# A change to a kernel

A Trainium2 kernel in Tile for eight cores. Each change is traced through the code before it is run; then its result is given, and at the end why.

## The inputs

From the reference program:

~~~python
D_MODEL = 1024
BATCH = 1
SEQ = 512
DEPTH = 1
SSM_D_INNER = 1024
SSM_HEAD_DIM = 64
SSM_HEADS = SSM_D_INNER // SSM_HEAD_DIM
SSM_GROUPS = 2
SSM_STATE = 128
SSM_CONV = 4
SSM_CHUNK = 128
SSM_XBC = SSM_D_INNER + 2 * SSM_GROUPS * SSM_STATE
SSM_NORM_EPS = 1e-5
NSA_HEADS = 16
NSA_KV_HEADS = 4
NSA_HEAD_DIM = 64
NSA_Q = NSA_HEADS * NSA_HEAD_DIM
NSA_KV = NSA_KV_HEADS * NSA_HEAD_DIM
CMP_BLOCK = 32
CMP_STRIDE = 16
CMP_HIDDEN = NSA_HEAD_DIM
SLC_BLOCK = 64
SLC_TOP_N = 16
N_LOCAL_BLOCKS = 2
FORCED_SCORE = 1e4
WINDOW = 512
SLC_Q_BLOCK = 16
WIN_Q_BLOCK = 128
ROPE_THETA = 10000.0
D_MIX = SSM_D_INNER + NSA_Q
IN_SPLITS = (SSM_D_INNER, SSM_XBC, SSM_HEADS, NSA_Q, 6 * NSA_KV, 3 * NSA_HEADS)
D_IN_PROJ = 5184
D_FF = 2816
FFN_CONV = 3
NORM_EPS = 1e-6
kernel_name = "hymba_ssd_nsa_convffn_layer"
~~~

The reference program's inputs, by name, type and shape, before any split over the cores:

~~~text
x: bfloat16 [1, 512, 1024]
norm1_g: bfloat16 [1, 1024]
w_in: bfloat16 [1, 1024, 5184]
ssm_conv_w: bfloat16 [1, 4, 1536]
ssm_conv_b: bfloat16 [1, 1536]
ssm_dt_bias: bfloat16 [1, 16]
ssm_a_log: bfloat16 [1, 16]
ssm_d: bfloat16 [1, 16]
ssm_norm_g: bfloat16 [1, 1024]
cmp_k_pos: bfloat16 [1, 32, 64]
cmp_k_w1: bfloat16 [1, 2048, 64]
cmp_k_b1: bfloat16 [1, 64]
cmp_k_w2: bfloat16 [1, 64, 64]
cmp_v_pos: bfloat16 [1, 32, 64]
cmp_v_w1: bfloat16 [1, 2048, 64]
cmp_v_b1: bfloat16 [1, 64]
cmp_v_w2: bfloat16 [1, 64, 64]
attn_norm_g: bfloat16 [1, 1024]
w_out: bfloat16 [1, 2048, 1024]
norm2_g: bfloat16 [1, 1024]
ffn_w_up: bfloat16 [1, 1024, 5632]
ffn_conv_w: bfloat16 [1, 3, 5632]
ffn_conv_b: bfloat16 [1, 5632]
ffn_w_down: bfloat16 [1, 2816, 1024]
final_norm_g: bfloat16 [1024]
~~~

## The kernel

This version passes the check below. Parts that the changes do not touch are left out, as marked.

~~~python
import numpy as np
import ml_dtypes
import concourse.bass as bass
from concourse import mybir
from concourse.libnrt import PhysicalAddress, get_dma_mask_from_physical, logical_to_physical_core_id
F = mybir.dt.float32
B = mybir.dt.bfloat16
ALU = mybir.AluOpType
ACTF = mybir.ActivationFunctionType
AX = mybir.AxisListType
ds = bass.ds
NEG = -1e30
def input_shard_spec():
    return {}
def _consts():
    bf = ml_dtypes.bfloat16
    i = np.arange(128)
    ident = np.eye(128)
    R = np.zeros((128, 128))
    for m in range(128):
        if m % 64 < 32:
            R[m + 32, m] = -1.0
        else:
            R[m - 32, m] = 1.0
    sel_s = np.zeros((128, 128))
    sel_w = np.zeros((128, 128))
    for m in range(128):
        sel_s[m % 64, m] = 1.0
        sel_w[64 + m % 64, m] = 1.0
    triu = (i[:, None] <= i[None, :]).astype(np.float64)
    maskT = np.where(i[:, None] <= i[None, :], 0.0, NEG)
    maskN = np.where(i[:, None] >= i[None, :], 0.0, NEG)
    ones = np.ones((128, 128))
    t = np.arange(512)
    n = np.arange(128)
    mcT = np.where((n[:, None] < 31) & (n[:, None] * 16 + 31 <= t[None, :]), 0.0, NEG)
    mcN = mcT[:32, :].T.reshape(4, 128, 32).transpose(1, 0, 2).reshape(128, 128)
    valid = np.ones((128, 128))
    valid[:31, :] = 0.0
    big = np.concatenate([triu, maskT, maskN, mcN, mcT, valid[:, :8]], axis=1).astype(bf)
    rope = np.concatenate([R, sel_s, R @ sel_s, sel_w, R @ sel_w], axis=1).astype(bf)
    inv = 1.0 / (10000.0 ** (np.arange(0, 64, 2) / 64.0))
    ang = t[None, :] * inv[:, None]
    cs = np.concatenate([np.tile(np.cos(ang), (4, 1)), np.tile(np.sin(ang), (4, 1))], axis=1).astype(bf)
    return ident.astype(bf), big, cs, rope
def kernel(tc, ins, outs):
    nc = tc.nc
    out = outs[0]
    PE, ACT, DVE, POOL, SP = nc.tensor, nc.scalar, nc.vector, nc.gpsimd, nc.sync
    pid = nc.partition_id()
    gid = pid // 4
    kvh = pid // 2
    identnp, bignp, csnp, ropenp = _consts()
    ident_d = nc.inline_tensor(identnp, name="c_ident")
    big_d = nc.inline_tensor(bignp, name="c_big")
    cs_d = nc.inline_tensor(csnp, name="c_cs")
    rope_d = nc.inline_tensor(ropenp, name="c_rope")
    with tc.sbuf_pool(name="sb", bufs=1) as sb, tc.psum_pool(name="psp", bufs=1) as pp, \
            tc.sbuf_pool(name="wk", bufs=2) as wk, \
            tc.manual_schedule():
        def ps1(name="ps1", dt=F, shape=None):
            return pp.tile(shape or [128, 512], dt, tag="ps1", bufs=4, name=name)
        def ps2(name="ps2", dt=F, shape=None):
            return pp.tile(shape or [128, 1024], dt, tag="ps2", bufs=2, name=name)
        def rsq(o, i_, n, e):
            ACT.activation(o, i_, ACTF.Sqrt, scale=1.0 / n, bias=epst[0:o.shape[0], e:e + 1])
            DVE.reciprocal(o, o)
        epst = sb.tile([128, 2], F, name="epst")
        DVE.memset(epst[:, 0:1], 1e-6)
        DVE.memset(epst[:, 1:2], 1e-5)
        junk = sb.tile([128, 1], F, name="junk")
        def preload(fn):
            ACT.activation(junk[:], epst[:, 0:1], fn)
        h2a = [sb.tile([128, 8, 256], B, name=f"h2a{i}") for i in range(2)]
        r2a = sb.tile([128, 8, 64], F, name="r2a")
        yr = [sb.tile([128, 8, 64], B, name=f"yr{i}") for i in range(2)]
        ur = [sb.tile([128, 8, 64], B, name=f"ur{i}") for i in range(3)]
        ones_b = sb.tile([128, 128], B, name="ones_b")
        DVE.memset(ones_b[:], 1.0)
        cs_ = sb.tile([128, 512], B, name="cs_")
        DVE.memset(cs_[64:128, :], 0.0)
        hs = sb.tile([128, 128], B, name="hs")
        DVE.memset(hs[:], 0.0)
        mpad = sb.tile([128, 3, 128], B, name="mpad")
        DVE.memset(mpad[:], 0.0)
        vca = sb.tile([128, 65], B, name="vca")
        DVE.memset(vca[:], 1.0)
        xpads = []
        for j in range(4):
            xp = sb.tile([128, 516], B, name=f"xpad{j}")
            DVE.memset(xp[:, 0:3], 0.0)
            xpads.append(xp)
        ident = sb.tile([128, 128], B, name="ident")
        prA = sb.tile([8, 128], B, name="prA")
        ACT.dma_start(out=prA[:], in_=ins["norm1_g"][0].rearrange("(a b) -> a b", b=128))
        prow = sb.tile([32, 128], B, name="prow")
        DVE.memset(prow[:], 0.0)
        preload(ACTF.Sqrt)
        cw = ins["ssm_conv_w"][0]
        cb = ins["ssm_conv_b"][0].unsqueeze(0)
        pl = [(prow[0:4, :], cw[:, ds(pid * 128, 128)]), (prow[12:13, :], cb[:, ds(pid * 128, 128)])]
        for j, off in ((1, gid * 128 + 1024), (2, gid * 128 + 1280)):
            pl.append((prow[4 * j:4 * j + 4, :], cw[:, ds(off, 128)]))
            pl.append((prow[12 + j:13 + j, :], cb[:, ds(off, 128)]))
        POOL.dma_start(out=prow[15:16, 0:64], in_=ins["cmp_k_b1"][0].unsqueeze(0))
        POOL.dma_start(out=prow[15:16, 64:128], in_=ins["cmp_v_b1"][0].unsqueeze(0))
        xt4 = sb.tile([128, 4, 1024], B, name="xt4", tag="A8")
        xt = [xt4[:, i, :] for i in range(4)]
        xn4 = sb.tile([128, 4, 1024], B, name="xn4", tag="B8")
        for i in range(4):
            if i == 1:
                SP.dma_start(out=ident[:], in_=ident_d[:, :])
            SP.dma_start(out=xt[i], in_=ins["x"][0, i * 128:(i + 1) * 128, :])
        wT = sb.tile([128, 8, 896], B, name="wT", tag="WT")
        wN = sb.tile([128, 8, 136], B, name="wN")
        win = ins["w_in"][0].rearrange("(k p) c -> p k c", p=128)
        def wload(dst, c0, off, n):
            SP.dma_start(out=dst[:, :, c0:c0 + n], in_=win[:, :, ds(off, n)])
        w2 = sb.tile([128, 192], B, name="w2")
        DVE.memset(w2[:], 0.0)
        prow2 = sb.tile([32, 128], B, name="prow2")
        pf = sb.tile([8, 352], B, name="pf")
        fw = ins["ffn_conv_w"][0]
        fb = ins["ffn_conv_b"][0].unsqueeze(0)
        for n, (c0, off) in enumerate(((0, pid * 128 + 1024), (128, gid * 128 + 2048), (256, gid * 128 + 2304), (384, pid * 128))):
            wload(wT, c0, off, 128)
            for o_, i_ in pl[2 * n:2 * n + 2]:
                SP.dma_start(out=o_, in_=i_)
        wload(wT, 512, pid * 128 + 2576, 128)
        cs = sb.tile([128, 1024], B, name="cs", tag="CSY")
        SP.dma_start(out=cs[:], in_=cs_d[:, :])
        wload(wT, 640, kvh * 64 + 3600 + 512, 64)
        wload(wT, 704, kvh * 64 + 3600 + 1024, 64)
        ropec = sb.tile([128, 640], B, name="ropec")
        SP.dma_start(out=ropec[:], in_=rope_d[:, :])
        wload(wT, 768, kvh * 64 + 3600, 64)
        wload(wT, 832, kvh * 64 + 3600 + 256, 64)
        SP.dma_start(out=w2[0:64, 0:64], in_=ins["cmp_k_w2"][0])
        wload(wN, 0, kvh * 64 + 3600 + 768, 64)
        SP.dma_start(out=w2[0:64, 64:128], in_=ins["cmp_k_w2"][0])
        wload(wN, 64, kvh * 64 + 3600 + 1280, 64)
        smallbc = sb.tile([128, 6], B, name="smallbc")
        for j, nm in enumerate(("ssm_dt_bias", "ssm_a_log", "ssm_d")):
            POOL.dma_start(out=smallbc[:, 2 * j:2 * j + 2],
                           in_=ins[nm][0].unsqueeze(0)[:, ds(pid * 2, 2)].to_broadcast([128, 2]))
        wload(wN, 128, pid * 2 + 2560, 2)
        wload(wN, 130, pid * 6 + 5136, 6)
        big = sb.tile([128, bignp.shape[1]], B, name="big")
        SP.dma_start(out=big[:], in_=big_d[:, :])
        SP.dma_start(out=w2[64:128, 128:192], in_=ins["cmp_v_w2"][0])
        pg = [(ins[nm][0] if nm != "final_norm_g" else ins[nm]).rearrange("(a b) -> a b", b=128)
              for nm in ("norm2_g", "ssm_norm_g", "attn_norm_g", "final_norm_g")]
        for j in range(3):
            SP.dma_start(out=prow2[8 * j:8 * j + 8, :], in_=pg[j])
        Rm, selsI, selsR, selwI, selwR = [ropec[:, k * 128:(k + 1) * 128] for k in range(5)]
        triu, maskT, maskN, mcN = [big[:, k * 128:(k + 1) * 128] for k in range(4)]
        mcT = big[:, 512:1024]
        valid = big[:, 1024:1025]
        pcA = sb.tile([128, 8], F, name="pcA")
        pwm = ps1("pwm")
        def warm(p, n):
            for _ in range(n):
                PE.matmul(p, lhsT=ones_b[:], rhs=ones_b[:], start=True, stop=True)
        warm(pwm[:, 0:128], 22)
        pt = ps2("pt", B, [128, 1024])
        PE.transpose(pt[:, 0:8], prA[:, :], ident[0:8, 0:8])
        DVE.tensor_copy(pcA[:], pt[:, 0:8])
        hT = [sb.tile([128, 4, 512], B, name=f"hT{i}") for i in range(2)]
        ss = sb.tile([128, 4], F, name="ss")
        rs = sb.tile([128, 4], F, name="rs")
        phs = [[ps1(f"php{a}{b}", B, [128, 4, 256]) for b in range(2)] for a in range(2)]
        def n1_tr(i):
            for k in range(8):
                PE.transpose(phs[i // 2][k // 4][:, k % 4, (i % 2) * 128:(i % 2) * 128 + 128], xt[i][:, k * 128:(k + 1) * 128], ident[:])
        def n1_ev(a):
            sl = slice(a * 256, (a + 1) * 256)
            for k in range(8):
                b = k // 4
                if k < 4:
                    DVE.tensor_scalar(out=hT[0][:, k, sl], in0=phs[a][b][:, k % 4, :], scalar1=pcA[:, k:k + 1], scalar2=None, op0=ALU.mult)
                else:
                    ACT.activation(hT[1][:, k - 4, sl], phs[a][b][:, k % 4, :], ACTF.Copy, scale=pcA[:, k:k + 1])
# ... lines 183 to 189 left out
        DVE.tensor_tensor_reduce(out=xn4[:, 1, :], in0=xt[1], in1=xt[1], scale=1.0, scalar=0.0,
                                 op0=ALU.mult, op1=ALU.add, accum_out=ss[:, 1:2])
        DVE.tensor_tensor_reduce(out=xn4[:, 2, :], in0=xt[2], in1=xt[2], scale=1.0, scalar=0.0,
                                 op0=ALU.mult, op1=ALU.add, accum_out=ss[:, 2:3])
# ... lines 194 to 196 left out
        rsh = sb.tile([128, 4], B, name="rsh")
        rsl = sb.tile([128, 4], B, name="rsl")
        DVE.tensor_copy(rsh[:], rs[:])
        DVE.tensor_tensor(rsl[:], rs[:], rsh[:], ALU.subtract)
        w1 = sb.tile([128, 32, 128], B, name="w1", tag="w1")
        POOL.memset(w1[0:64, :, 64:128], 0.0)
        POOL.memset(w1[64:128, :, 0:64], 0.0)
        xo = sb.tile([128, 1024], B, name="xo")
        POOL.memset(xo[64:128, :], 0.0)
        vaug = sb.tile([128, 4, 2, 65], B, name="vaug")
        POOL.memset(vaug[:], 1.0)
        trf = sb.tile([128, 256], F, name="trf")
        POOL.memset(trf[:, 128:256], 1.0)
        posr = sb.tile([32, 128], B, name="posr")
        SP.dma_start(out=posr[:, 0:64], in_=ins["cmp_k_pos"][0])
        SP.dma_start(out=posr[:, 64:128], in_=ins["cmp_v_pos"][0])
        SP.dma_start(out=w1[0:64, :, 0:64], in_=ins["cmp_k_w1"][0].rearrange("(j d) h -> d j h", d=64))
        SP.dma_start(out=prow2[24:32, :], in_=pg[3])
        SP.dma_start(out=pf[0:3, :], in_=fw[:, ds(pid * 352, 352)])
        SP.dma_start(out=w1[64:128, :, 64:128], in_=ins["cmp_v_w1"][0].rearrange("(j d) h -> d j h", d=64))
        SP.dma_start(out=pf[3:4, :], in_=fb[:, ds(pid * 352, 352)])
        SP.dma_start(out=pf[4:7, :], in_=fw[:, ds(pid * 352 + 2816, 352)])
        SP.dma_start(out=pf[7:8, :], in_=fb[:, ds(pid * 352 + 2816, 352)])
        wo = sb.tile([128, 16, 1024], B, name="wo")
        wov = ins["w_out"][0].rearrange("(k p) c -> p k c", p=128)
        for j in (2, 3, 0, 1):
            SP.dma_start(out=wo[:, 4 * j:4 * j + 4, :], in_=wov[:, 4 * j:4 * j + 4, :])
        SP.dma_start(out=xo[0:64, :], in_=ins["x"][0, ds(pid * 64, 64), :])
        wu = sb.tile([128, 8, 2, 352], B, name="wu")
        wuv = ins["ffn_w_up"][0].rearrange("(k p) c -> p k c", p=128)
        for j in range(2):
            SP.dma_start(out=wu[:, :, j, :], in_=wuv[:, :, ds(pid * 352 + j * 2816, 352)])
        wd = [sb.tile([128, 8, 1024], B, name=f"wd{i}", tag=("WD0", "WD1", "WT")[i]) for i in range(3)]
        wdv = ins["ffn_w_down"][0].rearrange("(r q) c -> q r c", q=352)
        def wdload(n0, n1, gate=True):
            for n in range(n0, n1):
                i, q = n // 4, n % 4
                w = min(128, 352 - 128 * i)
                if gate:
                    DVE.memset(wd[i][0:w, 2 * q, 0:1], 0.0)
                SP.dma_start(out=wd[i][0:w, 2 * q:2 * q + 2, :], in_=wdv[128 * i:128 * i + w, 2 * q:2 * q + 2, :])
        wdload(0, 2, False)
        def projT(c0, name, p=None):
            p = ps1(name) if p is None else p
            for k in range(8):
                PE.matmul(p[:], lhsT=wT[:, k, c0:c0 + 128], rhs=hT[k // 4][:, k % 4, :], start=(k == 0), stop=(k == 7))
            return p
        cosT = sb.tile([128, 512], F, name="cosT", tag="TMT")
        sinT = sb.tile([128, 512], F, name="sinT", tag="TCE")
        def rope_in(p, nm):
            xc = sb.tile([128, 512], B, name=f"xc_{nm}", tag=f"xc_{nm}")
            xs_ = sb.tile([128, 512], B, name=f"xs_{nm}", tag=f"xs_{nm}")
            DVE.tensor_tensor(xc[:], p[:], cosT[:], ALU.mult)
            DVE.tensor_tensor(xs_[:], p[:], sinT[:], ALU.mult)
            return xc, xs_
        def rope_mm(xc, xs_, I, R, dst):
            p = ps1("rp")
            PE.matmul(p[:], lhsT=I, rhs=xc[:], start=True, stop=False)
            PE.matmul(p[:], lhsT=R, rhs=xs_[:], start=False, stop=True)
            ACT.copy(dst, p[:])
        qT = sb.tile([128, 512], B, name="qT", tag="qT")
        kd = [sb.tile([128, 512], B, name=f"kd{j}", tag=f"kd{j}") for j in range(2)]
        kvc = sb.tile([128, 512], B, name="kvc", tag="kvc")
        xbc = [sb.tile([128, 512], B, name=f"xbc{j}", tag=f"xbc{j}") for j in range(3)]
        pc = sb.tile([128, 32], F, name="pc")
        cacc = sb.tile([128, 4, 512], F, name="cacc", tag="A8")
        cac2 = sb.tile([128, 4, 512], F, name="cac2", tag="B8")
        def conv_a(j):
            a_, c_ = cacc[:, j, :], cac2[:, j, :]
            xp = xpads[j]
            ACT.activation(a_, xp[:, 3:515], ACTF.Identity, scale=pc[:, 4 * j + 3:4 * j + 4], bias=pc[:, 12 + j:13 + j])
            ACT.activation(c_, xp[:, 1:513], ACTF.Copy, scale=pc[:, 4 * j + 1:4 * j + 2])
        def conv_d(j):
            a_, c_ = cacc[:, j, :], cac2[:, j, :]
            xp = xpads[j]
            DVE.scalar_tensor_tensor(out=a_, in0=xp[:, 2:514], scalar=pc[:, 4 * j + 2:4 * j + 3], in1=a_, op0=ALU.mult, op1=ALU.add)
            DVE.scalar_tensor_tensor(out=c_, in0=xp[:, 0:512], scalar=pc[:, 4 * j:4 * j + 1], in1=c_, op0=ALU.mult, op1=ALU.add)
            POOL.tensor_tensor(a_, a_, c_, ALU.add)
        def conv_s(j):
            ACT.activation(xbc[j][:], cacc[:, j, :], ACTF.Silu)
        m_a = sb.tile([128, 3, 8], F, name="m_a")
        def snat(ty, i):
            L = 128 * (i + 1)
            psn = ps2("psn", F, [128, 2, 512])
            for h in range(2):
                hp = slice(64 * h, 64 * h + 64)
                PE.matmul(psn[:, h, 0:L], lhsT=qT[hp, i * 128:(i + 1) * 128], rhs=kd[ty][hp, 0:L], start=True, stop=False)
            for h in range(2):
                PE.matmul(psn[:, h, i * 128:L], lhsT=ident[:], rhs=maskN, start=False, stop=True)
            return psn
        def snat2(i):
            L = 128 * (i + 1)
            psn = ps2("psn2", F, [128, 2, 2, 256])
            for ty in range(2):
                for h in range(2):
                    hp = slice(64 * h, 64 * h + 64)
                    PE.matmul(psn[:, h, ty, 0:L], lhsT=qT[hp, i * 128:(i + 1) * 128], rhs=kd[ty][hp, 0:L], start=(ty == 0), stop=False, skip_group_check=True)
            for ty in range(2):
                for h in range(2):
                    PE.matmul(psn[:, h, ty, i * 128:L], lhsT=ident[:], rhs=maskN, start=False, stop=(ty == 1), skip_group_check=True)
            DVE.tensor_reduce(out=m_a[:, 0:2, 2 * i:2 * i + 2].rearrange("p t h -> p h t"), in_=psn[:, :, :, 0:L], axis=AX.X, op=ALU.max)
        def smax(ty, i, psn):
            DVE.tensor_reduce(out=m_a[:, ty, 2 * i:2 * i + 2], in_=psn[:, :, 0:128 * (i + 1)], axis=AX.X, op=ALU.max)
        p = projT(0, "p_xs")
        pB_ = projT(128, "p_B", ps2("p_B")[:, 0:512])
        prs = ps1("prs")
        for i in range(4):
            PE.matmul(prs[:, i * 128:(i + 1) * 128], lhsT=rsh[:, i:i + 1].to_broadcast([128, 128]), rhs=ident[:], start=True, stop=False)
            PE.matmul(prs[:, i * 128:(i + 1) * 128], lhsT=rsl[:, i:i + 1].to_broadcast([128, 128]), rhs=ident[:], start=False, stop=True)
        rsT = sb.tile([128, 512], F, name="rsT", tag="TEA")
        ACT.copy(rsT[:], prs[:])
        preload(ACTF.Silu)
        DVE.tensor_tensor(xpads[0][:, 3:515], p[:], rsT[:], ALU.mult)
        pt = ps1("pt1", B, [128, 1024])
        PE.transpose(pt[:, 0:32], prow[:, :], ident[0:32, 0:32])
        DVE.tensor_copy(pc[:], pt[:, 0:32])
        conv_a(0)
# ... lines 314 to 321 left out
        sz = sb.tile([128, 512], B, name="sz", tag="sz")
        conv_a(2)
        POOL.tensor_tensor(cosT[:], cs[:, 0:512], rsT[:], ALU.mult)
        POOL.tensor_tensor(sinT[:], cs[:, 512:1024], rsT[:], ALU.mult)
        pq_ = projT(512, "p_q")
        DVE.tensor_tensor(sz[:], p[:], rsT[:], ALU.mult)
# ... lines 328 to 338 left out
        dtg = sb.tile([128, 4, 8], F, name="dtg")
        DVE.tensor_tensor(dtg[:], pn[:, :, 128:136], rs[:].unsqueeze(2).to_broadcast([128, 4, 8]), ALU.mult)
        dtb = sb.tile([128, 6], F, name="dtb")
        DVE.tensor_copy(dtb[:], smallbc[:])
        dtr = sb.tile([128, 4, 2], F, name="dtr")
        DVE.tensor_tensor(dtr[:], dtg[:, :, 0:2], dtb[:, 0:2].unsqueeze(1).to_broadcast([128, 4, 2]), ALU.add)
        dt_ = sb.tile([128, 4, 2], F, name="dt_")
        rope_mm(qc, qs, ident[:], Rm, qT[:])
        ACT.activation(dt_[:], dtr[:], ACTF.Softplus)
        preload(ACTF.Exp)
        p = projT(768, "p_c")
        pc2 = sb.tile([128, 32], F, name="pc2")
        pt2 = ps1("pt2", B, [128, 1024])
        PE.transpose(pt2[:, 0:32], prow2[:, :], ident[0:32, 0:32])
        for i in range(3):
            w = min(128, 352 - 128 * i)
            PE.transpose(pt2[0:w, 32 + 8 * i:40 + 8 * i], pf[:, 128 * i:128 * i + w], ident[0:8, 0:8])
        PE.transpose(pt2[:, 64:96], posr[:, :], ident[0:32, 0:32])
        DVE.tensor_copy(pc2[:], pt2[:, 0:32])
        posT = sb.tile([128, 32], B, name="posT")
        DVE.tensor_copy(posT[:], pt2[:, 64:96])
        pcf = sb.tile([128, 24], F, name="pcf")
        DVE.tensor_copy(pcf[:, 0:16], pt2[:, 32:48])
        DVE.tensor_copy(pcf[0:96, 16:24], pt2[0:96, 48:56])
        def fold(lo, hi, eng=None):
            for k in range(lo, hi):
                if eng is ACT:
                    ACT.activation(wo[:, k, :], wo[:, k, :], ACTF.Copy, scale=pc2[:, 8 + k:9 + k])
                else:
                    (eng or DVE).tensor_scalar(out=wo[:, k, :], in0=wo[:, k, :], scalar1=pc2[:, 8 + k:9 + k], scalar2=None, op0=ALU.mult)
        POOL.tensor_copy(trf[:, 0:128], triu)
        fold(8, 9, POOL)
        cc_ = sb.tile([128, 512], B, name="cc_", tag="cc_")
# ... lines 372 to 377 left out
        for c in range(3):
            PE.transpose(px[:, 1, c * 128:(c + 1) * 128], xbc[1][:, c * 128:(c + 1) * 128], ident[:])
        rope_mm(kc_, ks_, selsI, selsR, kd[0][:])
        rope_mm(kc_, ks_, selwI, selwR, kd[1][:])
        ah = sb.tile([128, 2], F, name="ah")
        ACT.activation(ah[:], dtb[:, 2:4], ACTF.Exp)
        ge = sb.tile([128, 4, 6], F, name="ge")
        ACT.activation(ge[:], dtg[:, :, 2:8], ACTF.Exp, scale=-1.0)
        bn = sb.tile([128, 384], B, name="bn")
        ACT.copy(bn[:], px[:, 1, 0:384])
        for i in range(4):
            ACT.activation(vaug[:, i, :, 0:64], pn[:, i, 0:128].rearrange("p (t d) -> p t d", t=2), ACTF.Copy, scale=rs[:, i:i + 1])
        da = sb.tile([128, 4, 2], F, name="da")
        da2 = da[:].rearrange("p c h -> p (c h)")
        DVE.scalar_tensor_tensor(out=da[:], in0=dt_[:], scalar=-1.0, in1=ah[:].unsqueeze(1).to_broadcast([128, 4, 2]), op0=ALU.mult, op1=ALU.mult)
        dah = sb.tile([128, 8], B, name="dah")
        DVE.tensor_copy(dah[:], da2)
        dal = sb.tile([128, 8], B, name="dal")
        DVE.tensor_tensor(dal[:], da2, dah[:], ALU.subtract)
        xdt = sb.tile([128, 8, 64], B, name="xdt")
        xw = sb.tile([128, 8, 64], B, name="xw")
        pxv = px[:, 0, :].rearrange("p (c d) -> p c d", d=64)
        DVE.tensor_tensor(xdt[:], pxv, dt_[:].rearrange("p c h -> p (c h)").unsqueeze(2).to_broadcast([128, 8, 64]), ALU.mult)
        snat2(0)
        pa = ps1("pa")
        PE.matmul(pa[:, 0:8], lhsT=trf[:, 0:128], rhs=da2, start=True, stop=True)
        PE.matmul(pa[:, 8:16], lhsT=trf[:, 128:256], rhs=da2, start=True, stop=True)
        rope_mm(cc_, cs_, ident[:], Rm, kvc[:])
        acs = sb.tile([128, 24], F, name="acs")
        DVE.tensor_scalar(out=acs[:, 0:8], in0=pa[:, 0:8], scalar1=-1.0, scalar2=None, op0=ALU.mult)
        DVE.tensor_tensor(acs[:, 8:16], pa[:, 8:16], acs[:, 0:8], ALU.add)
        DVE.tensor_copy(acs[:, 16:24], pa[:, 8:16])
        edc = sb.tile([128, 16], F, name="edc")
# ... lines 411 to 413 left out
        EA = sb.tile([128, 1024], B, name="EA", tag="TEA")
        pA = []
        for q in range(2):
            pA.append(ps1(f"pA{q}"))
            for j in range(4):
                sl = slice(j * 128, (j + 1) * 128)
                jj = 4 * q + j
                PE.matmul(pA[q][:, sl], lhsT=dah[:, jj:jj + 1].to_broadcast([128, 128]), rhs=triu, start=(j == 0), stop=False, skip_group_check=True)
                PE.matmul(pA[q][:, sl], lhsT=dal[:, jj:jj + 1].to_broadcast([128, 128]), rhs=triu, start=False, stop=(j == 3), skip_group_check=True)
            ACT.activation(EA[:, 512 * q:512 * q + 512], pA[q][:], ACTF.Exp)
        s1 = snat(0, 3)
        POOL.tensor_tensor(xw[:], xdt[:], edc[:, 0:8].unsqueeze(2).to_broadcast([128, 8, 64]), ALU.mult)
        CE = sb.tile([128, 4, 2, 128], B, name="CE", tag="CE")
        POOL.tensor_tensor(CE[:], EA[:].rearrange("p (c h l) -> p c h l", c=4, h=2),
                           xbc[2][:].rearrange("p (c l) -> p c l", c=4).unsqueeze(2).to_broadcast([128, 4, 2, 128]), ALU.mult)
        fold(9, 11, POOL)
        seg = sb.tile([128, 1024], B, name="seg", tag="Tseg")
        for q in range(2):
            for j in range(4):
                PE.matmul(pA[q][:, j * 128:(j + 1) * 128], lhsT=ident[:], rhs=maskT, start=False, stop=(j == 3), skip_group_check=True)
            for j in range(4):
                jj = 4 * q + j
                ACT.activation(seg[:, jj * 128:(jj + 1) * 128], pA[q][:, j * 128:(j + 1) * 128], ACTF.Exp, bias=acs[:, jj:jj + 1])
        mTs = [sb.tile([128, 128], B, name=f"mTs{t}") for t in range(3)]
        def mneg(ty):
            DVE.tensor_scalar(out=mpad[:, ty, 0:8], in0=m_a[:, ty, :], scalar1=-1.0, scalar2=None, op0=ALU.mult)
        def mtp(ty):
            p = ps1("pmT", B, [128, 1024])
            PE.transpose(p[:, 0:128], mpad[:, ty, :], ident[:])
            return p
        def mcp(ty, p):
            DVE.tensor_copy(mTs[ty][:], p[:, 0:128])
        smax(0, 3, s1)
        mneg(0)
        s0 = snat(1, 2)
# ... lines 449 to 453 left out
        mcp(0, p_m)
        s1 = snat(1, 3)
        PT = [sb.tile([128, 4, 2, 512], B, name=f"PT{ty}", tag="AB"[ty] + "8") for ty in range(2)]
        def st(ty, kt):
            q0 = kt * 128
            n = 512 - q0
            pS = ps2("pS", F, [128, 2, 512])
            for h in range(2):
                hp = slice(64 * h, 64 * h + 64)
                PE.matmul(pS[:, h, 0:n], lhsT=kd[ty][hp, q0:q0 + 128], rhs=qT[hp, q0:512], start=True, stop=False)
            for h in range(2):
                PE.matmul(pS[:, h, 0:128], lhsT=ident[:], rhs=maskT, start=False, stop=False)
                for i in range(kt, 4):
                    PE.matmul(pS[:, h, (i - kt) * 128:(i - kt + 1) * 128], lhsT=ident[:, 2 * i + h:2 * i + h + 1].to_broadcast([128, 128]),
                              rhs=mTs[ty][:], start=False, stop=(i == 3))
            ACT.activation(PT[ty][:, kt, :, q0:512], pS[:, :, 0:n], ACTF.Exp, scale=0.125)
        fold(12, 13, ACT)
        st(0, 0)
        smax(1, 3, s1)
        mneg(1)
        for j in range(32):
            PE.matmul(ph[:, 32:63], lhsT=w1[:, j, :], rhs=kvc[:, j:j + 481:16], start=(j == 0), stop=(j == 31))
        p_m = mtp(1)
        hb = sb.tile([128, 1], F, name="hb")
        DVE.tensor_tensor(hb[:], ph[:, 0:1], pc[:, 15:16], ALU.add)
        hu = sb.tile([128, 31], F, name="hu")
        DVE.tensor_scalar(out=hu[:], in0=ph[:, 32:63], scalar1=hb[:], scalar2=None, op0=ALU.add)
        he = sb.tile([128, 31], F, name="he")
        ACT.activation(he[:], hu[:], ACTF.Exp, scale=-1.0)
# ... lines 483 to 489 left out
        for c in range(4):
            sl = slice(c * 128, (c + 1) * 128)
            PE.matmul(pcb[:, sl], lhsT=xbc[1][:, sl], rhs=xbc[2][:, sl], start=True, stop=True)
        DVE.tensor_scalar(out=he[:], in0=he[:], scalar1=1.0, scalar2=None, op0=ALU.add)
        DVE.reciprocal(he[:], he[:])
        DVE.tensor_tensor(hs[:, 0:31], hu[:], he[:], ALU.mult)
        st(0, 2)
        prv = sb.tile([128, 3, 128], B, name="prv")
        DVE.tensor_copy(prv[:, 0, :], pst[:, 0:128])
        for c in (1, 2):
            for h in range(2):
                hs_ = slice(h * 64, h * 64 + 64)
                DVE.scalar_tensor_tensor(out=prv[:, c, hs_], in0=prv[:, c - 1, hs_], scalar=edc[:, 8 + 2 * c + h:9 + 2 * c + h],
                                         in1=pst[:, c * 128 + h * 64:c * 128 + h * 64 + 64], op0=ALU.mult, op1=ALU.add)
# ... lines 504 to 506 left out
        kcT = sb.tile([128, 128], B, name="kcT")
        DVE.tensor_copy(kcT[:], pk2[:, 0:128])
        DVE.tensor_copy(vca[:, 0:64], pk2[:, 128:192])
        st(0, 3)
        fold(13, 14, ACT)
        st(1, 0)
        MT = sb.tile([128, 4, 2, 128], B, name="MT", tag="TMT")
        DVE.tensor_tensor(MT[:], seg[:].rearrange("p (c h l) -> p c h l", c=4, h=2),
                          pcb[:].rearrange("p (c l) -> p c l", c=4).unsqueeze(2).to_broadcast([128, 4, 2, 128]), ALU.mult)
        dcol = sb.tile([128, 1], F, name="dcol")
        DVE.tensor_copy(dcol[0:64, :], dtb[0:64, 4:5])
        DVE.tensor_copy(dcol[64:128, :], dtb[64:128, 5:6])
        pz = ps2("pcn", F, [128, 2, 512])
        for h in range(2):
            hp = slice(64 * h, 64 * h + 64)
            for i in range(4):
                PE.matmul(pz[:, h, i * 32:(i + 1) * 32], lhsT=qT[hp, i * 128:(i + 1) * 128], rhs=kcT[hp, 0:32], start=(i == 0), stop=False, skip_group_check=True)
        for h in range(2):
            PE.matmul(pz[:, h, 0:128], lhsT=ident[:], rhs=mcN, start=False, stop=True, skip_group_check=True)
        DVE.tensor_reduce(out=m_a[:, 2, :].rearrange("p (i h) -> p h i", h=2),
                          in_=pz[:, :, 0:128].rearrange("p h (i n) -> p h i n", n=32), axis=AX.X, op=ALU.max)
        mneg(2)
        py = ps1("py")
        for c in range(4):
            for h in range(2):
                o_ = py[64 * h:64 * h + 64, c * 128:(c + 1) * 128]
                PE.matmul(o_, lhsT=xdt[:, 2 * c + h, :], rhs=MT[:, c, h, :], start=True, stop=(c == 0))
                if c > 0:
                    PE.matmul(o_, lhsT=prv[:, c - 1, h * 64:h * 64 + 64], rhs=CE[:, c, h, :], start=False, stop=True)
        p_m = mtp(2)
        ysend = [sb.tile([128, 8, 64], B, name=f"ysend{b}") for b in range(2)]
        yt = sb.tile([128, 512], F, name="yt", tag="CSY")
        DVE.scalar_tensor_tensor(out=yt[:], in0=xbc[0][:], scalar=dcol[:], in1=py[:], op0=ALU.mult, op1=ALU.add)
# ... lines 540 to 542 left out
        dfc = sb.tile([128, 3, 128], B, name="dfc", tag="DC")
        for t in range(3):
            POOL.tensor_scalar(out=dfc[0:96, t, 0:96], in0=ident[0:96, 0:96], scalar1=pcf[0:96, 20 + t:21 + t], scalar2=None, op0=ALU.mult)
        dgf = sb.tile([128, 8, 128], B, name="dgf")
        fin = [h2a[j][:, :, :] for j in range(2)]
        with tc.collective(replica_groups=[list(range(8))], sems=10,
                           shared_outs=[yr[0][:], yr[1][:], h2a[0][:], h2a[1][:], r2a[:], ur[0][:], ur[1][:], ur[2][:]]) as cc:
            def xchg(k, o, i_, **kw):
                inc = cc.remote_dma_broadcast_einops(o, i_, remote_sem=cc.sems[k], **kw)
                cc.wait_inc(cc.sems[k], inc, acquire=[o])
            xchg(0, yr[0][:], ysend[0][:], rearrange="R p S f -> S p R f")
            gate = sb.tile([128, 4, 2, 3], F, name="gate")
            gv = gate[:].rearrange("p i h t -> p i (h t)")
            DVE.tensor_scalar(out=gv, in0=ge[:], scalar1=1.0, scalar2=None, op0=ALU.add)
            DVE.reciprocal(gv, gv)
            vld = sb.tile([128, 1], F, name="vld")
            DVE.tensor_copy(vld[:], valid)
            for h in range(2):
                DVE.tensor_scalar(out=gate[:, 0, h, 0:1], in0=gate[:, 0, h, 0:1], scalar1=vld[:], scalar2=None, op0=ALU.mult)
            fold(11, 12)
            PTc = sb.tile([128, 2, 512], B, name="PTc")
            pS = ps2("pSc", F, [128, 2, 512])
            for h in range(2):
                hp = slice(64 * h, 64 * h + 64)
                PE.matmul(pS[:, h, :], lhsT=kcT[hp, :], rhs=qT[hp, :], start=True, stop=False)
            for h in range(2):
                PE.matmul(pS[:, h, :], lhsT=ident[:], rhs=mcT, start=False, stop=False)
                for i in range(4):
                    PE.matmul(pS[:, h, i * 128:(i + 1) * 128], lhsT=ident[:, 2 * i + h:2 * i + h + 1].to_broadcast([128, 128]),
                              rhs=mTs[2][:], start=False, stop=(i == 3))
            ACT.activation(PTc[:], pS[:], ACTF.Exp, scale=0.125)
            def pv(i):
                po = ps1("po", F, [128, 2, 3, 65])
                isl = slice(i * 128, (i + 1) * 128)
                for h in range(2):
                    PE.matmul(po[:, h, 0, :], lhsT=PTc[:, h, isl], rhs=vca[:], start=True, stop=True)
                    for ty in range(2):
                        for kt in range(i + 1):
                            PE.matmul(po[:, h, 1 + ty, :], lhsT=PT[ty][:, kt, h, isl], rhs=vaug[:, kt, ty, :], start=(kt == 0), stop=(kt == i))
                coef = wk.tile([128, 2, 3], F, name="coef")
                DVE.reciprocal(coef[:], po[:, :, :, 64])
                DVE.tensor_tensor(coef[:], gate[:, i, :, :], coef[:], ALU.mult)
                tmp = wk.tile([128, 3, 2, 64], B, name="tmpo")
                DVE.tensor_tensor(tmp[:].rearrange("p t h d -> p h t d"), po[:, :, :, 0:64],
                                  coef[:].unsqueeze(3).to_broadcast([128, 2, 3, 64]), ALU.mult)
                return tmp
            def po2(i, tmp):
                isl = slice(i * 128, (i + 1) * 128)
                for ty in range(3):
                    PE.matmul(poT[:, isl], lhsT=tmp[:, ty, :, :].rearrange("p h d -> p (h d)"), rhs=ident[:], start=(ty == 0), stop=(ty == 2))
                ACT.copy(ysend[1][:, 2 * i:2 * i + 2, :], poT[:, isl].rearrange("p (s t) -> p s t", t=64))
            poT = ps1("poT")
            sq = sb.tile([128, 8, 64], B, name="sq", tag="sq")
            yg = sb.tile([128, 8, 64], B, name="yg")
            ygn = [sb.tile([128, 4, 64], B, name=f"ygn{g}") for g in range(2)]
            rr = sb.tile([128, 3, 64], F, name="rr")
            st(1, 2)
            DVE.tensor_tensor(sq[:], yr[0][:], yr[0][:], ALU.mult)
            POOL.tensor_tensor(yg[:], yr[0][:], pc2[:, 8:16].unsqueeze(2).to_broadcast([128, 8, 64]), ALU.mult)
            wdload(2, 5)
            t0 = pv(0)
# ... lines 604 to 607 left out
            for m in range(8):
                PE.matmul(pxv_[:, m, :], lhsT=xo[:, m * 128:(m + 1) * 128], rhs=ident[:, 0:64], start=(m == 0), stop=False, skip_group_check=True)
            pqv = pxa[:, 1, 0:128]
            for g in range(2):
# ... lines 612 to 624 left out
            for g in range(2):
                if g:
                    DVE.reciprocal(rr[:, 1, :], rr[:, 1, :])
                DVE.tensor_tensor(ygn[g][:], yg[:, 4 * g:4 * g + 4, :], rr[:, g, :].unsqueeze(1).to_broadcast([128, 4, 64]), ALU.mult)
            for g in range(2):
                for m in range(8):
                    for r in range(4):
                        PE.matmul(pxv_[:, m, :], lhsT=wo[:, 4 * g + r, m * 128:(m + 1) * 128], rhs=ygn[g][:, r, :], start=False, stop=(g == 1 and m == 7 and r == 3), skip_group_check=True)
            sqn = sb.tile([128, 8, 64], B, name="sqn")
            DVE.tensor_tensor(sqn[:], yr[1][:], yr[1][:], ALU.mult)
            wdload(5, 7)
            pxb = [ps1(f"pxb{j}", F, [128, 4, 64]) for j in range(2)]
            x1 = sb.tile([128, 8, 64], F, name="x1", tag="TMT")
            h2s = [sb.tile([128, 4, 64], B, name=f"h2s{j}") for j in range(2)]
            sq2 = sb.tile([128, 512], B, name="sq2", tag="cc_")
            def omm(m):
                for r in range(8):
                    PE.matmul(pxb[m // 4][:, m % 4, :], lhsT=wo[:, 8 + r, m * 128:(m + 1) * 128], rhs=yr[1][:, r, :],
                              start=(m % 4 == 0 and r == 0), stop=(m % 4 == 3 and r == 7), skip_group_check=True)
# ... lines 644 to 666 left out
            r2 = sb.tile([128, 64], F, name="r2")
# ... lines 668 to 674 left out
            us = [sb.tile([128, 512], B, name=f"us{i}", tag=("xc_q", "xs_q", "xc_k")[i]) for i in range(3)]
            DVE.memset(us[2][96:128, :], 0.0)
            upad = [xp[:, 1:515] for xp in xpads]
            pups = {}
            def up(i, j, half):
                w = min(128, 352 - 128 * i)
                if half == 0:
                    pups[i, j] = ps1("pup")
                p = pups[i, j]
                for k in range(4):
                    PE.matmul(p[0:w, :], lhsT=wu[:, 4 * half + k, j, 128 * i:128 * i + w], rhs=h2v[half][:, :, k, :],
                              start=(half == 0 and k == 0), stop=(half == 1 and k == 3))
            def uev(i, j, u_):
                w = min(128, 352 - 128 * i)
                DVE.tensor_tensor(u_[0:w, 2:514], pups[i, j][0:w, :], r2v[0:w, :], ALU.mult)
            def glu(i, g_, v_, bias):
                w = min(128, 352 - 128 * i)
                sg = sb.tile([128, 512], B, name=f"sg{i}", tag=("qT", "kd0", "kd1")[i])
                ACT.activation(sg[0:w, :], g_, ACTF.Silu, bias=bias)
                return sg
            def vc_a(i, j, u_):
                w = min(128, 352 - 128 * i)
                c = [pcf[0:w, i * 8 + j * 4 + t:i * 8 + j * 4 + t + 1] for t in range(4)]
                ta, tb, td = [sb.tile([128, 512], B, name=f"ct{i}{j}{n}", tag=g) for n, g in enumerate((("xbc0", "xbc1", "xbc2"), ("kvc", "cc_", "xs_k"))[j])]
                ACT.activation(ta[0:w, :], u_[0:w, 2:514], ACTF.Identity, scale=c[2], bias=c[3])
                ACT.activation(tb[0:w, :], u_[0:w, 1:513], ACTF.Copy, scale=c[1])
                DVE.tensor_scalar(out=td[0:w, :], in0=u_[0:w, 0:512], scalar1=c[0], scalar2=None, op0=ALU.mult)
                return ta, tb, td, w
            def vc_d(t):
                ta, tb, td, w = t
                DVE.tensor_tensor(td[0:w, :], td[0:w, :], ta[0:w, :], ALU.add)
                DVE.tensor_tensor(td[0:w, :], td[0:w, :], tb[0:w, :], ALU.add)
                return td[0:w, :]
            def usend(i):
                xchg(5 + i, ur[i][:], us[i][:].rearrange("p (s t) -> p s t", t=64), rearrange="R p S f -> S p R f")
            def pconv(n, i, u_):
                w = min(128, 352 - 128 * i)
                p2 = ps1("pfc")
                for t in range(3):
                    PE.matmul(p2[0:w, :], lhsT=dfc[0:w, n * 3 + t, 0:w], rhs=u_[0:w, t:t + 512], start=(t == 0), stop=(t == 2))
                return p2
            def vcomb(i, v, sg):
                DVE.tensor_tensor(us[i][:], v, sg[:], ALU.mult)
                usend(i)
            def comb(i, p2, sg):
                w = min(128, 352 - 128 * i)
                DVE.scalar_tensor_tensor(out=us[i][0:w, :], in0=p2[0:w, :], scalar=pcf[0:w, i * 8 + 7:i * 8 + 8],
                                         in1=sg[0:w, :], op0=ALU.add, op1=ALU.mult)
                usend(i)
# ... lines 724 to 750 left out
            def down(i, lo, hi):
                w = min(128, 352 - 128 * i)
                for m in range(lo, hi):
                    for r in range(8):
                        PE.matmul(pd[m // 4][:, m % 4, :], lhsT=wd[i][0:w, r, m * 128:(m + 1) * 128], rhs=ur[i][0:w, r, :],
                                  start=(i == 0 and m % 4 == 0 and r == 0), stop=(i == 2 and r == 7), skip_group_check=True)
# ... lines 757 to 763 left out
            x2 = [sb.tile([128, 4, 64], B, name=f"x2{h}") for h in range(2)]
            sq3 = [sb.tile([128, 4, 64], B, name=f"sq3{h}") for h in range(2)]
# ... lines 766 to 777 left out
            r3 = sb.tile([128, 1], F, name="r3")
            rsq(r3[:], pf3[:], 1024, 0)
            osb = [sb.tile([128, 256], B, name=f"osb{j}") for j in range(2)]
# ... lines 781 to 799 left out
~~~

## The check

Each version is built for the chip and then run in the instruction-level simulator with its race detector on. The run must end, and the outputs must be finite and agree with the reference within bounds. A version can fail by a data race, a semaphore race, a deadlock, NaN or inf, wrong values, a read of memory that it has not written, or a refusal by the build. The simulator fills memory that was never written with NaN and refuses most reads of bytes that still belong to an earlier tile. Tile gives a tile its slot at its first write; tiles of one tag take their slots in the order in which the code first writes them, while other ready work may be reordered; a deadlock over slots is found when the kernel is built.

## Change 1, to the kernel above

~~~diff
--- before.py
+++ after.py
@@ -275,14 +275,20 @@
         def conv_s(j):
             ACT.activation(xbc[j][:], cacc[:, j, :], ACTF.Silu)
         m_a = sb.tile([128, 3, 8], F, name="m_a")
+        def padd(d0, d1, m, stop):
+            for n, (d, hp) in enumerate(((d0, 0), (d1, 64), (d1, 0), (d0, 64))):
+                PE.matmul(d, lhsT=ident[hp:hp + 64, :], rhs=m[hp:hp + 64, :], start=False, stop=stop, skip_group_check=True)
+        def pshift(d, h, i, mt, stop):
+            c = 64 * h + 2 * i + h
+            PE.matmul(d, lhsT=ident[64 * h:64 * h + 64, c:c + 1].to_broadcast([64, 128]), rhs=mt[64 * h:64 * h + 64, :],
+                      start=False, stop=stop, skip_group_check=True)
         def snat(ty, i):
             L = 128 * (i + 1)
             psn = ps2("psn", F, [128, 2, 512])
             for h in range(2):
                 hp = slice(64 * h, 64 * h + 64)
-                PE.matmul(psn[:, h, 0:L], lhsT=qT[hp, i * 128:(i + 1) * 128], rhs=kd[ty][hp, 0:L], start=True, stop=False)
-            for h in range(2):
-                PE.matmul(psn[:, h, i * 128:L], lhsT=ident[:], rhs=maskN, start=False, stop=True)
+                PE.matmul(psn[:, h, 0:L], lhsT=qT[hp, i * 128:(i + 1) * 128], rhs=kd[ty][hp, 0:L], start=True, stop=False, skip_group_check=True)
+            padd(psn[:, 0, i * 128:L], psn[:, 1, i * 128:L], maskN, True)
             return psn
         def snat2(i):
             L = 128 * (i + 1)
@@ -292,8 +298,7 @@
                     hp = slice(64 * h, 64 * h + 64)
                     PE.matmul(psn[:, h, ty, 0:L], lhsT=qT[hp, i * 128:(i + 1) * 128], rhs=kd[ty][hp, 0:L], start=(ty == 0), stop=False, skip_group_check=True)
             for ty in range(2):
-                for h in range(2):
-                    PE.matmul(psn[:, h, ty, i * 128:L], lhsT=ident[:], rhs=maskN, start=False, stop=(ty == 1), skip_group_check=True)
+                padd(psn[:, 0, ty, i * 128:L], psn[:, 1, ty, i * 128:L], maskN, ty == 1)
             DVE.tensor_reduce(out=m_a[:, 0:2, 2 * i:2 * i + 2].rearrange("p t h -> p h t"), in_=psn[:, :, :, 0:L], axis=AX.X, op=ALU.max)
         def smax(ty, i, psn):
             DVE.tensor_reduce(out=m_a[:, ty, 2 * i:2 * i + 2], in_=psn[:, :, 0:128 * (i + 1)], axis=AX.X, op=ALU.max)
@@ -436,7 +441,8 @@
                 ACT.activation(seg[:, jj * 128:(jj + 1) * 128], pA[q][:, j * 128:(j + 1) * 128], ACTF.Exp, bias=acs[:, jj:jj + 1])
         mTs = [sb.tile([128, 128], B, name=f"mTs{t}") for t in range(3)]
         def mneg(ty):
-            DVE.tensor_scalar(out=mpad[:, ty, 0:8], in0=m_a[:, ty, :], scalar1=-1.0, scalar2=None, op0=ALU.mult)
+            DVE.tensor_scalar(out=mpad[:, ty, :].rearrange("p (a b) -> p a b", b=64)[:, :, 0:8],
+                              in0=m_a[:, ty, :].unsqueeze(1).to_broadcast([128, 2, 8]), scalar1=-1.0, scalar2=None, op0=ALU.mult)
         def mtp(ty):
             p = ps1("pmT", B, [128, 1024])
             PE.transpose(p[:, 0:128], mpad[:, ty, :], ident[:])
@@ -460,12 +466,11 @@
             pS = ps2("pS", F, [128, 2, 512])
             for h in range(2):
                 hp = slice(64 * h, 64 * h + 64)
-                PE.matmul(pS[:, h, 0:n], lhsT=kd[ty][hp, q0:q0 + 128], rhs=qT[hp, q0:512], start=True, stop=False)
-            for h in range(2):
-                PE.matmul(pS[:, h, 0:128], lhsT=ident[:], rhs=maskT, start=False, stop=False)
-                for i in range(kt, 4):
-                    PE.matmul(pS[:, h, (i - kt) * 128:(i - kt + 1) * 128], lhsT=ident[:, 2 * i + h:2 * i + h + 1].to_broadcast([128, 128]),
-                              rhs=mTs[ty][:], start=False, stop=(i == 3))
+                PE.matmul(pS[:, h, 0:n], lhsT=kd[ty][hp, q0:q0 + 128], rhs=qT[hp, q0:512], start=True, stop=False, skip_group_check=True)
+            padd(pS[:, 0, 0:128], pS[:, 1, 0:128], maskT, False)
+            for i in range(kt, 4):
+                for h in range(2):
+                    pshift(pS[:, h, (i - kt) * 128:(i - kt + 1) * 128], h, i, mTs[ty], i == 3)
             ACT.activation(PT[ty][:, kt, :, q0:512], pS[:, :, 0:n], ACTF.Exp, scale=0.125)
         fold(12, 13, ACT)
         st(0, 0)
@@ -517,12 +522,11 @@
         DVE.tensor_copy(dcol[0:64, :], dtb[0:64, 4:5])
         DVE.tensor_copy(dcol[64:128, :], dtb[64:128, 5:6])
         pz = ps2("pcn", F, [128, 2, 512])
-        for h in range(2):
-            hp = slice(64 * h, 64 * h + 64)
-            for i in range(4):
+        for i in range(4):
+            for h in range(2):
+                hp = slice(64 * h, 64 * h + 64)
                 PE.matmul(pz[:, h, i * 32:(i + 1) * 32], lhsT=qT[hp, i * 128:(i + 1) * 128], rhs=kcT[hp, 0:32], start=(i == 0), stop=False, skip_group_check=True)
-        for h in range(2):
-            PE.matmul(pz[:, h, 0:128], lhsT=ident[:], rhs=mcN, start=False, stop=True, skip_group_check=True)
+        padd(pz[:, 0, 0:128], pz[:, 1, 0:128], mcN, True)
         DVE.tensor_reduce(out=m_a[:, 2, :].rearrange("p (i h) -> p h i", h=2),
                           in_=pz[:, :, 0:128].rearrange("p h (i n) -> p h i n", n=32), axis=AX.X, op=ALU.max)
         mneg(2)
@@ -564,12 +568,11 @@
             pS = ps2("pSc", F, [128, 2, 512])
             for h in range(2):
                 hp = slice(64 * h, 64 * h + 64)
-                PE.matmul(pS[:, h, :], lhsT=kcT[hp, :], rhs=qT[hp, :], start=True, stop=False)
-            for h in range(2):
-                PE.matmul(pS[:, h, :], lhsT=ident[:], rhs=mcT, start=False, stop=False)
-                for i in range(4):
-                    PE.matmul(pS[:, h, i * 128:(i + 1) * 128], lhsT=ident[:, 2 * i + h:2 * i + h + 1].to_broadcast([128, 128]),
-                              rhs=mTs[2][:], start=False, stop=(i == 3))
+                PE.matmul(pS[:, h, :], lhsT=kcT[hp, :], rhs=qT[hp, :], start=True, stop=False, skip_group_check=True)
+            padd(pS[:, 0, :], pS[:, 1, :], mcT, False)
+            for i in range(4):
+                for h in range(2):
+                    pshift(pS[:, h, i * 128:(i + 1) * 128], h, i, mTs[2], i == 3)
             ACT.activation(PTc[:], pS[:], ACTF.Exp, scale=0.125)
             def pv(i):
                 po = ps1("po", F, [128, 2, 3, 65])
~~~

### Trace

1. The hunks, in order.
 - New helpers `padd` and `pshift`: PE matmuls with 64-row operands from `ident` and a mask, or from `mTs`.
 - `snat`: the mask add goes through `padd`, into tag ps2, shape [128, 2, 512] fp32, with h selecting a 2 KiB bank.
 - `snat2`: the same, on [128, 2, 2, 256], with h again one bank (2*256 fp32).
 - `mneg`: writes columns 0:8 and 64:72 of `mpad[:, ty, :]`.
 - `st`: `padd`, then `pshift` with h as the inner loop.
 - `pz`: the loops over i and h are exchanged, then `padd`.
 - The `pSc` block: `padd` over 512 columns, then `pshift`.
 - No semaphore, pool tag or tile size changes.

2. Does `padd` still add the whole mask? `lhsT=ident[hp:hp + 64, :]` with `rhs=m[hp:hp + 64, :]` gives, at output row m, mask row m when hp <= m < hp+64, and 0 elsewhere. For d0 the list holds (d0, 0) and (d0, 64); for d1 it holds (d1, 64) and (d1, 0). Each destination receives both halves, so the sum is the full mask. The widths match: maskN and maskT are 128 wide, mcN is 128 wide, and mcT is 512 wide against `pS[:, 0, :]`. In `snat` with i=3, `i * 128:L` is 384:512, which is 128 columns. The arithmetic is right.

3. Does `pshift` select the right row? c = 64h + 2i + h, taken from rows 64h to 64h+63 of `ident`. For h=0, i=0, c=0; for h=0, i=3, c=6. For h=1, i=0, c=65; for h=1, i=3, c=71. The one in column c sits on row c, inside the slice, so row c of `mTs` is broadcast to all 128 outputs. Row c of `mTs` is column c of `mpad`, so columns 65 to 71 must hold the negated maxima.

4. Are they written? `mneg` views `mpad[:, ty, :]` as [128, 2, 64] and takes 0:8 of each half. Its input `m_a[:, ty, :].unsqueeze(1).to_broadcast([128, 2, 8])` has the same shape. Column 64+b gets -m_a[b], and b = 2i+h is the old index. The rest of `mpad` is zero from `DVE.memset(mpad[:], 0.0)`. `mtp` and `mcp` carry all 128 columns. The operands are SBUF on the Vector engine, which is legal.

5. Are the accumulation bits kept? In `pz` with i outer, the first matmul in bank 0 is i=0, h=0 with start, and the first in bank 1 is i=0, h=1 with start. Trips i=1 to 3 write columns 32 to 127 without start; their bits are clear, so they overwrite. No later start falls in either bank. In `snat2`, start is given only at ty=0, once per bank, and ty=1 overwrites at columns 256 and up. In `st`, both starts come before `padd`. No partial sum is lost.

6. Which array rows do these instructions use, and which banks? The old mask adds had K=128 and filled every row group, so no second row tile could run beside them. The old 64-row score products paired rows 64h with bank h: `qT[hp, ...]` into `psn[:, h, ...]`. Each bank saw one row tile at a time. `padd` now issues, in order:
 - (d0, rows 0-63), bank 0;
 - (d1, rows 64-127), bank 1;
 - (d1, rows 0-63), bank 1;
 - (d0, rows 64-127), bank 0.
The output of each spans 128 partitions, hence all four quadrants.

7. Can the second and third overlap? Both write bank 1, from row tile 64 and row tile 0. The TensorE page of the Trainium skill says matmuls on distinct row groups run concurrently, starting about 4 ns apart, and finish in program order. At N=128 warm, the first occupies rows 0-63 for about 53 ns. The second starts near 4 ns and ends near 57 ns. The third needs only rows 0-63, free near 53 ns, so it can start while the second still streams into the same bank. FIFO order of starts and ends does not separate them.

8. Is there something that orders them? The PSUM page of the Trainium skill states that two TensorE writes from different row tiles of one tiling mode into one bank and quadrant raise a collision, at four or more columns, and that software must synchronise them. Both instructions sit on PE in one queue with no wait printed between them, and both go to the same tile, so only queue order separates them. Across row tiles that order is not enough. The `skip_group_check=True` flag names the accumulation group check and supplies no wait.

9. Middle trip, `st(0, 0)`: after `padd` ends with (d0, rows 64-127) into `pS[:, 0, 0:128]`, the next instruction is `pshift` with i=0, h=0: rows 0-63 into the same `pS[:, 0, 0:128]`. Rows 0-63 become free when (d1, rows 0-63) ends, about 4 ns before the previous instruction ends. This is a second pair on bank 0, and on the very same bytes. The following pair, h=1 with rows 64-127 into bank 1, comes after (d1, rows 0-63), with the same question.

10. Within the `pshift` loop itself, is there trouble? h=0 uses rows 0-63 and bank 0, h=1 uses rows 64-127 and bank 1, so each row tile keeps its own bank. That part closes. The exchanged `pz` loop also keeps row tile h with bank h. Only `padd` crosses the pairing.

11. Last trip, `pSc`: `padd(pS[:, 0, :], pS[:, 1, :], mcT, False)` has N=512, and the overlap between second and third is again the start offset, on bank 1. The first place met in program order is `snat2(0)`, reached before `s1 = snat(0, 3)`: `padd` into `psn[:, 0, 0, 0:128]` and `psn[:, 1, 0, 0:128]`.

12. Weighing. The numbers, indices, initial contents and flags come out right, so wrong values by arithmetic, NaN and unwritten reads are unlikely; no slot or wait is added, so neither is a deadlock. What remains is two row tiles writing one PSUM bank with only queue order between them, first in `snat2(0)`. The uncertainty is whether the small overlap at the seam is counted by the check. The forecast is a PSUM bank conflict reported as a data race.

Verdict before the run: it fails with a data race (chance of passing: 36 in 100).

### Result

The version failed with a data race.

~~~text
concourse.bass_interp.WorkerRaceCondition: Worker process crashed during simulation: 1 (exit code 1), 2 (exit code 1), 3 (exit code 1), 4 (exit code 1), 5 (exit code 1), 6 (exit code 1), 7 (exit code 1), 8 (exit code 1)
Worker 1 raised bass_rust.PsumBankConflict: PSUM bank conflict (core 0): PE WRITE(psn2_549) and the earlier PE WRITE(psn2_549) both use PSUM bank 5, partitions 0-31, and nothing orders them: the earlier instruction is PE instruction #352 and engine PE is only synchronized with PE instructions through #340. PSUM collision: two Tensor Engine matmuls from different row tiles (stationary operands at SBUF partitions 64 and 0, tiling mode 64x128) write the same PSUM bank quadrant (partitions 0-127 and 0-127) without ordering. The PE array runs different row tiles of one tiling mode concurrently; on  [cut]
Prior Instruction I-555 :  PE Matmult out=[dt.float32@psn2_549_set+512:[[1024, 128], [1, 128]]] in=[dt.bfloat16@big_192_set+66304:[[1032, 64], [1, 128]], dt.bfloat16@ident_142_set+8192:[[128, 64], [1, 128]]] start_tensor_calc=False stop_tensor_calc=False tile_size=(64, 128) tile_position=(64, 0) ldweights=False  layer=timed_kernel
Current Instruction I-556 :  PE Matmult out=[dt.float32@psn2_549_set+512:[[1024, 128], [1, 128]]] in=[dt.bfloat16@big_192_set+256:[[1032, 64], [1, 128]], dt.bfloat16@ident_142_set:[[128, 64], [1, 128]]] start_tensor_calc=False stop_tensor_calc=False tile_size=(64, 128) tile_position=(0, 0) ldweights=False  layer=timed_kernel
Prior Instruction Traceback:
File "kernel.py", line 406, in kernel
snat2(0)
File "kernel.py", line 301, in snat2
padd(psn[:, 0, ty, i * 128:L], psn[:, 1, ty, i * 128:L], maskN, ty == 1)
File "kernel.py", line 280, in padd
PE.matmul(d, lhsT=ident[hp:hp + 64, :], rhs=m[hp:hp + 64, :], start=False, st
~~~

## Trying a fix

Steps 7 and 8 found it: PE #352 (I-555, rows 64) and I-556 (rows 0) write psn2_549 at +512, bank 5, unordered, from `snat2(0)`. The message is cut. One 128-row product per bank in `padd` mends step 9's seam and the `snat`, `st`, `pz`, `pSc` calls too.

~~~diff
--- before.py
+++ after.py
@@ -277,6 +277,6 @@
         m_a = sb.tile([128, 3, 8], F, name="m_a")
         def padd(d0, d1, m, stop):
-            for n, (d, hp) in enumerate(((d0, 0), (d1, 64), (d1, 0), (d0, 64))):
-                PE.matmul(d, lhsT=ident[hp:hp + 64, :], rhs=m[hp:hp + 64, :], start=False, stop=stop, skip_group_check=True)
+            for d in (d0, d1):
+                PE.matmul(d, lhsT=ident[:], rhs=m, start=False, stop=stop, skip_group_check=True)
         def pshift(d, h, i, mt, stop):
             c = 64 * h + 2 * i + h
~~~

A 128-row product fills the array, so no second row tile can run beside it, and the score products and `pshift` keep row tile h on bank h. The mask sum, flags and slots are unchanged. The new sequence is a 128-row write followed by a 64-row write in one bank; the passing kernel had only the reverse at these places. That, and numbers not yet reached by a run, are modest risks. Chance of passing: 88 in 100.

The patched version passed the check.

The run confirms that the named pair was the fault and that a 128-row product between 64-row products of one row tile in one bank passes; the patched version was not run on a chip. The patch cures the fault: no two row tiles of one tiling mode meet in a bank. It gives up the change's 64-row split of the mask adds, and with it their overlap. `pshift`, the doubled columns of `mneg` and the exchanged `pz` loop stay.

## Why change 1 failed

The deciding rule is on the PSUM page of the Trainium skill: two row tiles of one tiling mode may not write one bank quadrant unordered, and queue order between them does not count. Before the change, `lhsT=ident[:], rhs=maskN` used all 128 rows, and row tile `hp` wrote only bank h. The hazard is one of the chip too: that page measured error 1004 at four or more fp32 columns, and these writes have 128 (this kernel not run there).

The trace in hindsight. Steps 6 to 8 decided it, and they hold: they listed the four `padd` entries with row tile and bank, and picked (d1, rows 64-127) then (d1, rows 0-63), the pair reported. Step 11 placed it in `snat2(0)`, as the traceback does.

The doubt in step 12, "whether the small overlap at the seam is counted by the check", is settled: the missing order alone was enough. The second pair in step 9, from `padd` to `pshift` on `pS[:, 0, 0:128]`, was not reached by the failing run. The patched version does not have it: there `padd` uses all 128 rows, and `pshift` keeps row tile h on bank h, as step 10 found.

To carry over. When a 128-row matmul is split into 64-row halves, list row tile and PSUM bank for each successive PE write; two row tiles of one tiling mode reaching the same bank quadrant need more than queue order.
